# A change to a kernel

A Trainium2 kernel in raw Bass. Each change is traced through the code before it is run; then its result is given, and at the end why.

## The inputs

From the reference program:

~~~python
D_MODEL = 1024
BATCH = 1
SEQ = 512
DEPTH = 1
N_HEADS = 8
HEAD_DIM = 64
ATTN_WIDTH = N_HEADS * HEAD_DIM
KV_LATENT = 128
IDX_HEADS = 4
IDX_DIM = 32
TOPK_MAX = 256
Q_BLOCK = 128
ATTN_SCALE = HEAD_DIM ** -0.5
IDX_W_SCALE = (IDX_HEADS ** -0.5) * (IDX_DIM ** -0.5)
POOL_WINDOWS = (2, 4, 8, 16)
POOL_GROUPS = 4
POOL_GROUP_DIM = 128
POOL_WIDTH = POOL_GROUPS * POOL_GROUP_DIM
N_EXPERTS = 32
TOP_K = 4
D_FF = D_MODEL // 2
MOE_BLOCK = 512
SWIGLU_LIMIT = 7.0
SWIGLU_ALPHA = 1.702
RMS_EPS = 1e-6
COL_WIDTHS = (ATTN_WIDTH, KV_LATENT, IDX_HEADS * IDX_DIM, IDX_DIM, IDX_HEADS, POOL_WIDTH, D_MODEL, D_MODEL)
IN_WIDTH = sum(COL_WIDTHS)
SPLIT_OFFSETS = tuple(int(v) for v in np.cumsum(COL_WIDTHS)[:-1])
kernel_name = 'hybrid_dsa_pool_moe_adaln'
_drawn_inputs = setup_inputs
def setup_inputs(seed: int = 0) -> dict:
    key = jax.random.key(seed)
    ks = jax.random.split(key, 24)
    f32 = jnp.float32
    nrm = lambda k, shp, s: jax.random.normal(k, shp, f32) * s
    D = D_MODEL
    return {
        'x': nrm(ks[0], (BATCH, SEQ, D), 1.0),
        'c': nrm(ks[1], (BATCH, D), 1.0),
        'norm1_g': 1.0 + nrm(ks[2], (DEPTH, D), 0.05),
        'norm2_g': 1.0 + nrm(ks[3], (DEPTH, D), 0.05),
        'w_ada': nrm(ks[4], (DEPTH, D, 6 * D), 0.5 * D ** -0.5),
        'b_ada': nrm(ks[5], (DEPTH, 6 * D), 0.02),
        'w_in': nrm(ks[6], (DEPTH, D, IN_WIDTH), D ** -0.5),
        'kv_norm_g': 1.0 + nrm(ks[7], (DEPTH, KV_LATENT), 0.05),
        'w_uk': nrm(ks[8], (DEPTH, KV_LATENT, N_HEADS, HEAD_DIM), HEAD_DIM ** -0.5),
        'w_uv': nrm(ks[9], (DEPTH, KV_LATENT, N_HEADS, HEAD_DIM), KV_LATENT ** -0.5),
        'w_pool': nrm(ks[10], (DEPTH, POOL_GROUPS, POOL_GROUP_DIM, POOL_GROUP_DIM), POOL_GROUP_DIM ** -0.5),
        'pool_scale': 1.0 + nrm(ks[11], (DEPTH, POOL_WIDTH), 0.1),
        'w_a_up': nrm(ks[12], (DEPTH, ATTN_WIDTH, D), ATTN_WIDTH ** -0.5),
        'w_b_up': nrm(ks[13], (DEPTH, POOL_WIDTH, D), POOL_WIDTH ** -0.5),
        'w_out': nrm(ks[14], (DEPTH, D, D), D ** -0.5),
        'w_router': nrm(ks[15], (DEPTH, D, N_EXPERTS), D ** -0.5),
        'b_router': nrm(ks[16], (DEPTH, N_EXPERTS), 0.01),
        'w_gu': nrm(ks[17], (DEPTH, N_EXPERTS, D, 2 * D_FF), D ** -0.5),
        'b_gu': nrm(ks[18], (DEPTH, N_EXPERTS, 2 * D_FF), 0.02),
        'w_down': nrm(ks[19], (DEPTH, N_EXPERTS, D_FF, D), D_FF ** -0.5),
        'b_down': nrm(ks[20], (DEPTH, N_EXPERTS, D), 0.02),
        'final_g': 1.0 + nrm(ks[21], (D,), 0.05),
    }
def setup_inputs(seed=0):
    import zlib
    import numpy as np
    out = dict(_drawn_inputs(seed))
    spreads = {}
    factors = {'norm1_g': 2.991,
     'kv_norm_g': 4.879,
     'b_router': 11.006,
     'b_gu': 8.0,
     'b_down': 23.288,
     'norm2_g': 2.769}
    for name, (base, spread) in spreads.items():
        noise = np.random.default_rng([zlib.crc32(name.encode()), seed]).standard_normal(out[name].shape)
        drawn = base * np.exp(spread * noise) if base else spread * noise
        out[name] = __import__('jax').numpy.asarray(drawn.astype(out[name].dtype))
    for name, factor in factors.items():
        out[name] = (out[name] * factor).astype(out[name].dtype)
    return out
~~~

## The kernel

This version passes the check below. Parts that the changes do not touch are left out, as marked.

~~~python
from contextlib import ExitStack
import concourse.bass as bass
from concourse import mybir
from concourse.alu_op_type import AluOpType as ALU
F32 = mybir.dt.float32
BF16 = mybir.dt.bfloat16
F32R = mybir.dt.float32r
U32 = mybir.dt.uint32
ACT = mybir.ActivationFunctionType
AX = mybir.AxisListType
P = 128
T, D = 512, 1024
C = T // P
KD = D // P
H, HD = 8, 64
# ... lines 16 to 22 left out
NE, TOPK, DFF = 32, 4, 512
# ... lines 24 to 39 left out
CH = 512
# ... lines 41 to 43 left out
def trunk(nc, x, c, norm1_g, norm2_g, w_ada, b_ada, w_in, kv_norm_g, w_uk, w_uv, w_pool, pool_scale,
# ... lines 45 to 47 left out
    with ctx:
        def sb(name, shape, dt=F32):
            return ctx.enter_context(nc.sbuf_tensor(name, shape, dt))
        def sem(name):
            return ctx.enter_context(nc.semaphore(name))
        h2_dram = nc.dram_tensor("h2_rows", (T, HX), F32).ap()
        y_dram = nc.dram_tensor("moe_rows", (T, D), F32).ap()
# ... lines 55 to 60 left out
        T3 = sb("T3", [P, 3, T])
# ... lines 62 to 66 left out
        ident = sb("ident", [P, P])
        ones = sb("ones", [P, P])
        iota = sb("iota", [P, P], BF16)
# ... lines 70 to 88 left out
        wts = sb("wts", [P, C, NE])
        wth = sb("wth", [P, C, NE])
        rankm = sb("rankm", [P, C, NE])
        ixa = sb("ixa", [P, 2, NE])
# ... lines 93 to 99 left out
        ps = ctx.enter_context(nc.psum_tensor("ps", [P, 8, CH], F32))
# ... lines 101 to 104 left out
        parts.enter_context(nc.sbuf_tensor("parts_gap", [P, 4096], F32))
        h_lo = parts.enter_context(nc.sbuf_tensor("h_lo", [P, KD, T], F32R))
        parts.close()
        X = sb("X", [P, C, D])
        ring3 = sb("ring3", [P, 4096])
        ring = [ring012[:, 0, :], ring012[:, 1, :], ring012[:, 2, :], ring3[:, :]]
        early = ExitStack()
        hT = early.enter_context(nc.sbuf_tensor("hT", [P, KD, T], F32))
        area_b = early.enter_context(nc.sbuf_tensor("area_b", [P, 4096], F32))
        area_a = early.enter_context(nc.sbuf_tensor("area_a", [P, 4096], F32))
        early.close()
        late = sb("late", [P, 4, T])
# ... lines 117 to 134 left out
        g2b = attn[:, 3072:4096]
# ... lines 136 to 143 left out
        ukT = area_b[:, 512:1024].rearrange("p (i t) -> p i t", i=4)
# ... lines 145 to 152 left out
        lgT = T3[0:NE, 2, :]
# ... lines 154 to 160 left out
        braw = T3[0:3 * NE, 0:2, :].rearrange("p a t -> p (a t)")
# ... lines 162 to 164 left out
        Y = mix[:, 1024:3072].rearrange("p (b d) -> p b d", b=2)
        gt = mix[0:slots, 3072:3584]
        up1 = mix[0:slots, 3584:4096]
# ... lines 168 to 180 stand in the diff
            return w_in[0, :, at:at + width].rearrange("(k p) n -> p k n", p=P)
        PIECES = ([("a", j, ada_piece(j)) for j in range(4)]
                  + [("tok", 0, in_piece(COL_TOK, TOKW)), ("q", 0, in_piece(COL_Q, AW))]
                  + [("a", 4, ada_piece(4)), ("a", 5, ada_piece(5)), ("pool", 0, in_piece(COL_POOL, PW))]
                  + [("a", 6, ada_piece(6)), ("a", 7, ada_piece(7)), ("gb", 0, in_piece(COL_GB, CH))]
                  + [("a", 8, ada_piece(8)), ("a", 9, ada_piece(9)), ("gb", 1, in_piece(COL_GB + CH, CH))]
                  + [("a", 10, ada_piece(10)), ("a", 11, ada_piece(11))]
                  + [("wb", 0, w_b_up[0].rearrange("(k p) n -> p k n", p=P))]
                  + [("ga", i, in_piece(COL_GA + i * CH, CH)) for i in range(2)]
                  + [("wa", 0, w_a_up[0].rearrange("(k p) n -> p k n", p=P))]
                  + [("wo", i, w_out[0, :, i * CH:(i + 1) * CH].rearrange("(k p) n -> p k n", p=P))
                     for i in range(2)])
        FR = 4
        slot_of = [n if n < FR else (n - FR) % 3 for n in range(len(PIECES))]
        before = [None if n < FR else max(m for m in range(n) if slot_of[m] == slot_of[n])
                  for n in range(len(PIECES))]
        NFP = len(PIECES)
# ... lines 198 to 207 left out
        JOBS = ([("sv", 0, "D")]
# ... lines 209 to 239 left out
        for ch in range(C):
# ... lines 241 to 243 left out
            if ch > 1:
                JOBS += [("rout", ch - 2, "A")]
        JOBS += [("rout", 2, "A"), ("h2T", 6, "A"), ("h2T", 7, "A"), ("rout", 3, "A"), ("rt", 0, "D"), ("rank", 0, "D"),
                 ("ix", 0, "D"), ("ix", 1, "D")]
        number = {(k, i): n for n, (k, i, _) in enumerate(JOBS)}
        emptied = [sum(1 for j in JOBS[:n + 1] if j[2] == JOBS[n][2]) for n in range(len(JOBS))]
        def bank(kind, i=0):
            return ps[:, number[kind, i] % 8, :]
# ... lines 252 to 260 left out
        job_done = sem("job_done")
        by_act, by_vec = sem("by_act"), sem("by_vec")
        c_in, x_in, sv_in, kvg_in = sem("c_in"), sem("x_in"), sem("sv_in"), sem("kvg_in")
# ... lines 264 to 270 stand in the diff
        hT_ok = sem("hT_ok")
        ss2_ok = sem("ss2_ok")
        relu_used = sem("relu_used")
# ... lines 274 to 290 left out
        ta_done, actT_ok, dn_done, y_ok = sem("ta_done"), sem("actT_ok"), sem("dn_done"), sem("y_ok")
        y_added = sem("y_added")
# ... lines 293 to 296 left out
        ov_ta, ov_at, ov_dn, ov_y, ov_add = (sem("ov_" + n) for n in ("ta", "at", "dn", "y", "add"))
        ov_rk, ov_i1, ov_up, ov_wc = (sem("ov_" + n) for n in ("rk", "i1", "up", "wc"))
        OVER = (T - 1) // slots
# ... lines 300 to 305 stand in the diff
        def spread(row, n=D):
            return row.rearrange("(o n) -> o n", o=1).broadcast_to([P, n])
        def expert_pieces(e):
            gu = w_gu[0, bass.ds(e, 1), :, :].rearrange("a (k p) n -> p (a k) n", p=P)
            dn = w_down[0, bass.ds(e, 1), :, :].rearrange("a (k p) n -> p (a k) n", p=P)
            return gu[:, :, 0:DFF], gu[:, :, DFF:2 * DFF], dn
        SG, SU, SD = FR - 1, slot_of[NFP - 3], (slot_of[NFP - 2], slot_of[NFP - 1])
# ... lines 313 to 318 stand in the diff
            n = place[kind, i]
            eng.wait_ge(piece_in[slot_of[n]], 16 * (slot_of[:n + 1].count(slot_of[n])))
        BLOCKS = [(kind, m) for kind, count in (("q", 4), ("pool", PG), ("gb", KD), ("ga", KD)) for m in range(count)]
# ... lines 322 to 326 left out
        def merged_part(k, a):
            return wb_flat[:, buffer_of(("merged", k)), a, 0:T]
        def w_out_part(k, a):
            return wb_flat[:, buffer_of(("merged", k)), a, T:T + CH]
        def buffer_of(kb):
            return turn_no[kb] % 2
        def buffer_free(eng, kb):
            if turn_no[kb] >= 2:
# ... lines 335 to 337 left out
                else:
                    eng.wait_ge(job_done, number[kind, m] + 1)
# ... lines 340 to 348 left out
        def _(sp):
            sp.dma_start(cnd[:, 0, :], c[0, :].rearrange("(p k) -> p k", k=KD)).then_inc(c_in, 16)
            sp.dma_start(X[:, :, :], rows(x[0])).then_inc(x_in, 16)
            sp.dma_start(sv[0:16, :], b_ada[0, 0:2 * D].rearrange("(r n) -> r n", n=P)).then_inc(sv_in, 16)
            sp.dma_start(sv[16:24, :], norm1_g[0].rearrange("(r n) -> r n", n=P)).then_inc(sv_in, 16)
            sp.dma_start(sv[24:28, :], pool_scale[0].rearrange("(r n) -> r n", n=P)).then_inc(sv_in, 16)
            def used(n):
                kind, i, _ = PIECES[n]
                if kind == "a":
                    sp.wait_ge(acc_ok, i + 1)
                elif kind in ("wb", "wa"):
                    sp.wait_ge(u_lo_ok, KD if kind == "wb" else 2 * KD)
                elif kind in ("q", "pool", "gb", "ga"):
                    sp.wait_ge(b_lo_ok, block_no[LAST_JOB[kind, i]] + 1)
                else:
                    sp.wait_ge(job_done, number[LAST_JOB[kind, i]] + 1)
            for n, (kind, i, src) in enumerate(PIECES):
                if n >= FR:
                    used(before[n])
                sp.dma_start(piece(kind, i), src).then_inc(piece_in[slot_of[n]], 16)
                if n == 3:
                    sp.dma_start(kvgb[:, :], spread(kv_norm_g[0], LAT)).then_inc(kvg_in, 16)
                if n == 5:
                    sp.dma_start(wr[:, :, :], w_router[0].rearrange("(k p) n -> p k n", p=P)).then_inc(wr_in, 16)
                    sp.dma_start(br[:, :], b_router[0].rearrange("(e o) -> e o", o=1)).then_inc(wr_in, 16)
            sp.wait_ge(job_done, number["ga", KD - 1] + 1)
            for ch in range(C):
                sp.dma_start(X[:, ch, :], rows(x[0])[:, ch, :]).then_inc(x_back[ch], 16)
            srcs = expert_pieces(0)
            for j, slot, dst in ((1, SU, up_w), (0, SG, gate_w), (2, SD[0], down_w[0])):
                if j:
                    used(NFP - 4 + j)
                else:
                    sp.wait_ge(job_done, number["out", 2 * C - 2] + 1)
                sp.dma_start(dst, srcs[j]).then_inc(piece_in[slot], 16)
            def load_gate(e):
                sp.wait_ge(lo_ok, e * 2 * GP - GP)
                sp.dma_start(gate_w, expert_pieces(e)[0]).then_inc(piece_in[SG], 16)
            def load_rest(e, b, first=False, last=False):
                if first:
                    used(NFP - 1)
                    sp.dma_start(down_w[b], expert_pieces(e)[2]).then_inc(piece_in[SD[b]], 16)
                sp.wait_ge(lo_ok, e * 2 * GP)
                sp.dma_start(up_w, expert_pieces(e)[1]).then_inc(piece_in[SU], 16)
                if not last:
                    load_gate(e + 1)
                if not first:
                    sp.wait_ge(dn_done, e - 1)
                    sp.dma_start(down_w[b], expert_pieces(e)[2]).then_inc(piece_in[SD[b]], 16)
            load_gate(1)
            load_rest(1, 1, first=True)
            with sp.Fori(1, NE // 2 - 1) as i:
                load_rest(i * 2, 0)
                load_rest(i * 2 + 1, 1)
# ... lines 403 to 409 stand in the diff
                with sp.Fori(0, OVER) as r:
                    with sp.Fori(0, NE) as e:
                        sp.wait_ge(ov_go, r * NE + e + 1)
                        for d_, s_ in zip((gate_w, up_w, down_w[0]), expert_pieces(e)):
                            sp.dma_start(d_, s_).then_inc(ov_w, 16)
            sp.wait_ge(moe_done, 1)
            for ch in range(C):
                sp.dma_start(Yin[:, ch, :], rows(y_dram)[:, ch, :]).then_inc(y_in[ch], 16)
            for ch in range(C):
                sp.wait_ge(res_ok, ch + 1)
                sp.dma_start(rows(out[0])[:, ch, :], res[:, ch, :]).then_inc(out_done, 16)
            sp.wait_ge(out_done, 16 * C)
        @block.gpsimd
        def _(pool):
            chain = [0]
            def link(ins):
                chain[0] += 1
                ins.then_inc(pool_chain, 1)
                pool.wait_ge(pool_chain, chain[0])
# ... lines 429 to 431 left out
            link(nc.gpsimd.memset(ident[:, :], 0.0))
            link(nc.gpsimd.affine_select(out=ident[:, :], in_=ident[:, :], compare_op=ALU.not_equal, fill=1.0,
# ... lines 434 to 480 left out
            for g, w in enumerate(WINDOWS):
                block_low(block_no["pool", g] + 2)
                pool.wait_ge(by_act, emptied[number["pool", g]])
                if g == 0:
                    pool.wait_ge(job_done, number["qlat", H - 1] + 1)
                src, span, n = apad[:, g, :], 1, 0
                while span < w:
                    dst = win[:, n % 2, :]
                    link(nc.gpsimd.tensor_tensor(dst[:, PAD:PAD + T], src[:, PAD:PAD + T],
                                                 src[:, PAD - span:PAD - span + T], ALU.add))
                    src, span, n = dst, 2 * span, n + 1
                link(nc.gpsimd.tensor_tensor(dT[:, g, 0:PAD], src[:, PAD:2 * PAD], icnt[:, g, :], ALU.mult))
                link(nc.gpsimd.tensor_scalar(dT[:, g, PAD:T], src[:, 2 * PAD:PAD + T], 1.0 / w, 0.0,
                                             ALU.mult, ALU.add))
                nc.gpsimd.tensor_tensor(dT[:, g, :], dT[:, g, :], apad[:, g, PAD:PAD + T],
                                        ALU.subtract).then_inc(d_ok, 1)
            pool.wait_ge(select_ok, 1)
            pool.wait_ge(job_done, number["z", PG - 1] + 1)
# ... lines 499 to 504 left out
            pool.wait_ge(job_done, number["V", C - 1] + 1)
# ... lines 506 to 511 left out
            link(nc.gpsimd.tensor_copy(b3[2 * NE:3 * NE, :], bres[2 * NE:3 * NE, :]))
            link(nc.gpsimd.tensor_tensor(braw[2 * NE:3 * NE, :], bres[2 * NE:3 * NE, :],
                                         b3[2 * NE:3 * NE, :], ALU.subtract))
# ... lines 515 to 524 stand in the diff
                               ada_half[half]).then_inc(row_out, 16)
            pool.wait_ge(row_out, 32)
            pool.dma_start(g1b, spread(ada_dram[0])).then_inc(rows_in, 16)
            pool.dma_start(sh2b, spread(ada_dram[1])).then_inc(rows_in, 16)
            pool.dma_start(A2b, spread(ada_dram[2])).then_inc(rows_in, 16)
            pool.dma_start(n2b, spread(norm2_g[0])).then_inc(rows_in, 16)
            pool.wait_ge(job_done, number["A", KD - 1] + 1)
            link(nc.gpsimd.memset(XG[:, :, :], 0.0))
# ... lines 533 to 538 stand in the diff
            pool.dma_start(rows(h2_dram)[:, :, D:HX], wth[:, :, :]).then_inc(wt_out, 16)
            last_row = pool.to_reg(T - 1)
            def gather(b, done):
# ... lines 542 to 544 left out
            def scatter(b, which, done):
                pool.indirect_dma_start(out=y_dram, in_=Y[0:slots, b, :], in_offset=None,
                                        out_offset=bass.IndirectOffsetOnAxis(ap=which, axis=0),
                                        bounds_check=last_row, oob_is_err=False,
                                        compute_op=ALU.add).then_inc(done, 16)
            pool.wait_ge(h2_out, 16 * C)
            pool.wait_ge(wt_out, 16)
            pool.wait_ge(idx_ok, 1)
# ... lines 553 to 559 stand in the diff
            def gather_ahead(e, b):
                wait_apart(wc_ok, e + 1)
                nc.gpsimd.tensor_copy(iug[:, b:b + 1], idx[:, bass.ds(e + 2, 1)]).then_inc(iug_ok, 1)
                wait_apart(iug_ok, e + 1)
                gather(b, xg_in[b])
            def add_rows(e, b, first=False):
                if not first:
                    wait_apart(y_added, e * 16)
                nc.gpsimd.tensor_copy(ius[:, b:b + 1], idx[:, bass.ds(e, 1)]).then_inc(ius_ok, 1)
                pool.wait_ge(ius_ok, e + 1)
                wait_apart(y_ok, e + 1)
                scatter(b, ius[0:slots, b:b + 1], y_added)
            gather_ahead(0, 0)
            gather_ahead(1, 1)
            add_rows(0, 0, first=True)
            with pool.Fori(1, NE // 2 - 1) as i:
                gather_ahead(i * 2, 0)
                add_rows(i * 2 - 1, 1)
                gather_ahead(i * 2 + 1, 1)
                add_rows(i * 2, 0)
# ... lines 580 to 591 stand in the diff
                with pool.Fori(0, OVER) as r:
                    with pool.Fori(0, NE) as e:
                        n = r * NE + e
# ... lines 595 to 602 left out
        def _(act):
            chain = [0]
            def link(ins):
                chain[0] += 1
                ins.then_inc(act_chain, 1)
                act.wait_ge(act_chain, chain[0])
            def job(kind, i=0):
                act.wait_ge(job_done, number[kind, i] + 1)
# ... lines 611 to 622 left out
            for i in range(8):
                ch, half = i // 2, i % 2
                nc.scalar.activation(hT[:, 4 * half:4 * half + 4, ch * P:(ch + 1) * P],
                                     job("xT", i).rearrange("p (k t) -> p k t", k=4), ACT.Copy).then_inc(by_act, 1)
# ... lines 627 to 631 left out
            def block_high(n):
# ... lines 633 to 636 left out
                nc.scalar.activation(wb_hl[:, buffer_of(BLOCKS[n]), 0, :, :], block_w(n), ACT.Copy).then_inc(b_hi_ok, 1)
# ... lines 638 to 645 left out
            nc.scalar.activation(ukT[:, :, :].rearrange("p a l -> p (a l)"), job("uk"), ACT.Copy).then_inc(by_act, 1)
            for ch in range(C):
                nc.scalar.activation(T3[:, :, ch * P:(ch + 1) * P],
                                     job("tr", ch)[:, 0:3 * P].rearrange("p (a t) -> p a t", a=3),
                                     ACT.Copy).then_inc(by_act, 1)
# ... lines 651 to 659 left out
            def up_high(kind, m):
                front_came(act, "wb" if kind == "B" else "wa")
                buffer_free(act, (kind, m))
                nc.scalar.activation(wb_hl[:, buffer_of((kind, m)), 0, 0:PG, :], up_w_block(kind, m),
                                     ACT.Copy).then_inc(u_hi_ok, 1)
            index_chunk(1)
            for i in range(4):
                nc.scalar.activation(qT[:, i, :], job("q", i), ACT.Copy).then_inc(by_act, 1)
                block_high(block_no["q", i] + 2)
            for h in range(H):
                nc.scalar.activation(q_latT[:, h, :], job("qlat", h), ACT.Copy).then_inc(by_act, 1)
            index_chunk(2)
            for g in range(PG):
                nc.scalar.activation(apad[:, g, PAD:PAD + T], job("pool", g), ACT.Copy).then_inc(by_act, 1)
# ... lines 674 to 688 left out
            for g in range(NGR):
                ch, hh = g // 2, g % 2
                n = P * (ch + 1)
                for i in range(4):
                    src = job("PT", 4 * g + i)
                    nc.scalar.activation(pT[:, 0:ch + 1, i, :], src[:, 0:n].rearrange("p (s q) -> p s q", q=P),
                                         ACT.Copy).then_inc(by_act, 1)
                if g == NGR - 1:
                    act.wait_ge(job_done, number["L", 4 * NGR - 1] + 1)
# ... lines 698 to 704 left out
                nc.scalar.activation(o_latT[:, 4 * hh:4 * hh + 4, :].rearrange("p h q -> p (h q)"),
                                     job("O", g), ACT.Copy).then_inc(by_act, 1)
# ... lines 707 to 713 left out
                if hh:
                    nc.scalar.activation(oT[:, :, ch * P:(ch + 1) * P],
                                         job("V", ch).rearrange("p (a q) -> p a q", a=4),
                                         ACT.Copy).then_inc(by_act, 1)
# ... lines 718 to 721 left out
            act.wait_ge(job_done, number["B", KD - 1] + 1)
# ... lines 723 to 725 left out
            for m in range(KD):
                src = job("ga", m)
                if m >= 2:
                    act.wait_ge(by_vec, emptied[number["A", m - 2]])
# ... lines 730 to 732 left out
            def weights_high(e, up, first=False):
                came(act, SU if up else SG, e)
                w = up_w if up else gate_w
                for j in range(GP):
                    if not first:
                        act.wait_ge(granule_used, e * 2 * GP + (up * GP + j - NG + 1))
                    nc.scalar.activation(whl[:, j % NG, 0, :, :], w[:, j * GK:(j + 1) * GK, :],
                                         ACT.Copy).then_inc(hi_ok, 1)
            for k in range(KD):
                front_came(act, "wo", 0)
                act.wait_ge(by_vec, emptied[number["A", k]])
                buffer_free(act, ("merged", k))
                nc.scalar.activation(merged_part(k, 0), mT[:, k, :], ACT.Copy)
                nc.scalar.activation(w_out_part(k, 0), piece("wo", 0)[:, k, :], ACT.Copy).then_inc(o_hi_ok, 1)
            def h2T_copy(ch):
                for half in range(2):
                    nc.scalar.activation(h2T[:, 4 * half:4 * half + 4, ch * P:(ch + 1) * P],
                                         job("h2T", 2 * ch + half).rearrange("p (k t) -> p k t", k=4),
                                         ACT.Copy).then_inc(by_act, 1)
            def logits(ch):
                act.wait_ge(wr_in, 32)
                nc.scalar.activation(lgT[:, ch * P:(ch + 1) * P], job("rout", ch)[0:NE, 0:P], ACT.Identity,
                                     bias=br[:, 0:1]).then_inc(by_act, 1)
            for ch in range(C):
                act.wait_ge(by_vec, emptied[number["out", 2 * ch + 1]])
                link(nc.scalar.activation(sq, X[:, ch, :], ACT.Square, accum_out=ss3[:, ch:ch + 1]))
# ... lines 759 to 765 left out
            h2T_copy(C - 1)
            logits(C - 1)
            act.wait_ge(nm_ok, 1)
# ... lines 769 to 775 stand in the diff
                nc.scalar.activation(xgT[:, 4:8, :], turned(5), ACT.Copy).then_inc(ok, 1)
            def rows_high(e):
                act.wait_ge(tx_done, e + 1)
                nc.scalar.activation(xhl[:, 0, 0:4, :], turned(4), ACT.Copy)
                nc.scalar.activation(xhl[:, 0, 4:8, :], turned(5), ACT.Copy).then_inc(xh_ok, 1)
# ... lines 781 to 783 left out
            def token_weights(e, b):
                nc.scalar.activation(WC[0:slots, b:b + 1], XG[0:slots, b, bass.ds(e + D, 1)], ACT.Copy).then_inc(wc_ok, 1)
            def actT_copy(e):
                act.wait_ge(ta_done, e + 1)
                nc.scalar.activation(actT[:, :, :], turned(6), ACT.Copy).then_inc(actT_ok, 1)
            def expert(e, b, last=False):
# ... lines 790 to 795 left out
                if not last:
                    act.wait_ge(y_ok, e)
# ... lines 798 to 807 left out
            expert(2, 0)
            with act.Fori(1, NE // 2 - 1) as i:
# ... lines 810 to 816 stand in the diff
                with act.Fori(0, OVER) as r:
                    with act.Fori(0, NE) as e:
                        n = r * NE + e
# ... lines 820 to 824 left out
                        nc.scalar.activation(actT[:, :, :], turned(6), ACT.Copy).then_inc(ov_at, 1)
                        nc.scalar.activation(WC[0:slots, 0:1], XG[0:slots, 0, bass.ds(e + D, 1)], ACT.Copy).then_inc(ov_wc, 1)
            act.wait_ge(ss_ok, 1)
            link(nc.scalar.activation(ss4[:, 0:1], eps, ACT.Sqrt))
            for ch in range(C):
                act.wait_ge(x2_ok, ch + 1)
                link(nc.scalar.activation(res[:, ch, :], X[:, ch, :], ACT.Square, accum_out=ss4[:, ch:ch + 1]))
# ... lines 832 to 834 left out
        def _(dve):
            chain = [0]
            def link(ins):
                chain[0] += 1
                ins.then_inc(dve_chain, 1)
                dve.wait_ge(dve_chain, chain[0])
            def job(kind, i=0):
                dve.wait_ge(job_done, number[kind, i] + 1)
# ... lines 843 to 850 left out
            v.tensor_copy(svT[:, :], job("sv")[:, 0:28]).then_inc(by_vec, 1)
            def ada(j):
                front_came(dve, "a", j)
                if j == 8:
                    dve.wait_ge(job_done, number["z", PG - 1] + 1)
# ... lines 856 to 869 left out
            v.scalar_tensor_tensor(out=A1, in0=A1, scalar=1.0, in1=svT[:, 16:24], op0=ALU.add,
                                   op1=ALU.mult).then_inc(by_vec, 1)
            dve.wait_ge(by_vec, emptied[number["adac", 0]])
            dve.wait_ge(by_act, emptied[number["xT", 7]])
            for k in range(KD):
                v.tensor_scalar(hT[:, k, :], hT[:, k, :], A1[:, k:k + 1], sh1c[:, k:k + 1], ALU.mult,
                                ALU.add).then_inc(hT_ok, 1)
# ... lines 877 to 881 left out
            for ch in range(C):
                b_ = job("tok", ch)
                dve.wait_ge(ss2_ok, ch + 1)
                if ch >= 2:
                    dve.wait_ge(job_done, number["tr", ch - 2] + 1)
# ... lines 887 to 892 left out
                v.tensor_scalar(wi[:, ch, :], b_[:, 2 * P + IDIM:2 * P + IDIM + IH], IDX_SCALE, None,
                                ALU.mult).then_inc(by_vec, 1)
            dve.wait_ge(by_vec, emptied[number["tok", C - 1]])
# ... lines 896 to 1040 left out
            def x1_half(ch, half):
                b_ = job("out", 2 * ch + half)
                sl = slice(half * CH, (half + 1) * CH)
# ... lines 1044 to 1083 left out
            v.tensor_scalar(rankm[:, :, :], rankm[:, :, :], -1.0, None, ALU.add).then_inc(by_vec, 1)
            dve.wait_ge(by_vec, emptied[number["rank", 0]])
# ... lines 1086 to 1091 left out
            def gate_limit(e):
                dve.wait_ge(granule_used, e * 2 * GP + GP)
                v.tensor_scalar(gt, ps[0:slots, 0, :], LIMIT, None, ALU.min).then_inc(gt_ok, 1)
# ... lines 1095 to 1100 left out
            for g in range(NE // OHE):
# ... lines 1102 to 1104 left out
                v.tensor_tensor(oh[g % 2], iota[:, 0:slots].rearrange("p (a b s) -> p a b s", a=1, b=1)
                                .broadcast_to([P, OHE, C, slots]),
                                places.rearrange("p e (c o) -> p e c o", o=1).broadcast_to([P, OHE, C, slots]),
                                ALU.is_equal).then_inc(oh_ok, 1)
# ... lines 1109 to 1123 left out
            def weighted(e, b, reused=True):
                dve.wait_ge(dn_done, e + 1)
                dve.wait_ge(wc_ok, e + 1)
                if reused:
                    dve.wait_ge(y_added, e * 16 - 16)
                for half in range(2):
                    sl = slice(half * CH, (half + 1) * CH)
# ... lines 1131 to 1133 left out
                last.then_inc(y_ok, 1)
            def expert(e, first=False, last=False):
# ... lines 1136 to 1141 left out
                v.tensor_scalar(up1, ps[0:slots, 1, :], LIMIT, -LIMIT, ALU.min, ALU.max).then_inc(up_ok, 1)
                dve.wait_ge(up_ok, e + 1)
                v.scalar_tensor_tensor(out=up1, in0=up1, scalar=1.0, in1=gt, op0=ALU.add,
                                       op1=ALU.mult).then_inc(prod_ok, 1)
# ... lines 1146 to 1149 left out
                v.scalar_tensor_tensor(out=av, in0=th, scalar=1.0, in1=up1, op0=ALU.add,
                                       op1=ALU.mult).then_inc(av_ok, 1)
# ... lines 1152 to 1154 left out
            dve.wait_ge(g2_in, 16)
# ... lines 1156 to 1160 left out
            with dve.Fori(1, NE // 2 - 1) as i:
                expert(i * 2 + 1)
# ... lines 1163 to 1168 stand in the diff
            most = dve.value_load(cmaxi[0:1, 0:1], min_val=0, max_val=T)
            with dve.If(most > slots):
                with dve.Fori(0, OVER) as r:
                    v.tensor_scalar(rankm[:, :, :], rankm[:, :, :], -float(slots), None, ALU.add).then_inc(ov_rk, 1)
                    dve.wait_ge(ov_rk, r + 1)
                    dve.sem_inc(dve_steps, 1)
                    with dve.Fori(0, NE) as e:
                        n = r * NE + e
                        dve.wait_ge(ov_go, n + 1)
                        for ch in range(C):
                            last = v.tensor_scalar(oh[0][:, 0, ch, :], iota[:, 0:slots], rankm[:, ch, bass.ds(e, 1)], None,
                                                   ALU.is_equal)
                        last.then_inc(ov_oh, 1)
                        dve.wait_ge(ov_ix, n + 1)
                        b_ = ps[:, 7, :]
                        v.tensor_scalar(ixa[:, 0, 0:1], b_[:, 2:3], -NOWHERE, NOWHERE, ALU.mult, ALU.add)
                        v.tensor_scalar(ixa[:, 1, 0:1], b_[:, 0:1], float(P), None, ALU.mult).then_inc(ov_i1, 1)
                        dve.wait_ge(ov_i1, n * 2 + 1)
                        v.tensor_tensor(ixa[:, 1, 0:1], b_[:, 1:2], ixa[:, 1, 0:1], ALU.add).then_inc(ov_i1, 1)
                        dve.wait_ge(ov_i1, n * 2 + 2)
                        v.tensor_tensor(iug[:, 0:1], ixa[:, 0, 0:1], ixa[:, 1, 0:1], ALU.add).then_inc(ov_idx, 1)
                        dve.wait_ge(ov_gu, n * 2 + 1)
                        v.tensor_scalar(gt, ps[0:slots, 0, :], LIMIT, None, ALU.min).then_inc(ov_gt, 1)
                        dve.wait_ge(ov_gu, n * 2 + 2)
                        v.tensor_scalar(up1, ps[0:slots, 1, :], LIMIT, -LIMIT, ALU.min, ALU.max).then_inc(ov_up, 1)
                        dve.wait_ge(ov_up, n * 2 + 1)
                        v.scalar_tensor_tensor(out=up1, in0=up1, scalar=1.0, in1=gt, op0=ALU.add,
                                               op1=ALU.mult).then_inc(ov_up, 1)
                        dve.wait_ge(ov_up, n * 2 + 2)
                        dve.wait_ge(ov_th, n + 1)
                        v.scalar_tensor_tensor(out=av, in0=th, scalar=1.0, in1=up1, op0=ALU.add,
                                               op1=ALU.mult).then_inc(ov_av, 1)
                        dve.wait_ge(ov_wc, n + 1)
                        dve.wait_ge(ov_dn, n + 1)
                        for half in range(2):
                            sl = slice(half * CH, (half + 1) * CH)
                            last = v.scalar_tensor_tensor(out=Y[0:slots, 0, sl], in0=ps[0:slots, 2 + half, :],
# ... lines 1206 to 1219 stand in the diff
                link(v.reciprocal(rstd4[:, ch:ch + 1], ss4[:, ch:ch + 1]))
                v.scalar_tensor_tensor(out=res[:, ch, :], in0=X[:, ch, :], scalar=rstd4[:, ch:ch + 1], in1=fgb,
# ... lines 1222 to 1228 stand in the diff
            result(C - 1)
        @block.tensor
        def _(pe):
            mm = nc.tensor.matmul
            def start(kind, i=0):
                n = number[kind, i]
                if n >= 8:
                    pe.wait_ge(by_act if JOBS[n - 8][2] == "A" else by_vec, emptied[n - 8])
# ... lines 1237 to 1240 left out
            def chain(out_, pairs, done=None, by=1, start_=True):
                for n, (a, b) in enumerate(pairs):
                    last = mm(out_, a, b, start=(n == 0 and start_), stop=(n == len(pairs) - 1))
# ... lines 1244 to 1246 left out
            def emptied_by(kind, i=0):
                n = number[kind, i]
                pe.wait_ge(by_act if JOBS[n][2] == "A" else by_vec, emptied[n])
            pe.wait_ge(consts, 1)
            pe.wait_ge(sv_in, 48)
            nc.tensor.transpose(start("sv")[:, 0:28], sv[:, :], ident[0:28, 0:28]).then_inc(job_done, 1)
            for i in range(8):
# ... lines 1254 to 1259 left out
                last.then_inc(job_done, 1)
# ... lines 1261 to 1266 left out
            last.then_inc(job_done, 1)
            w = have("tok")
            for ch in range(C):
# ... lines 1270 to 1273 left out
                last.then_inc(job_done, 1)
# ... lines 1275 to 1278 left out
            last.then_inc(job_done, 1)
            for ch in range(C):
# ... lines 1281 to 1284 left out
                nc.tensor.transpose(b_[:, 2 * P:3 * P], qk[:, ch % 2, P:2 * P], ident[:, :]).then_inc(job_done, 1)
            def index_chunk(ch):
                emptied_by("tr", C - 1)
                for h in range(IH):
                    b_ = start("idx", 4 * ch + h)
                    r = slice(IDIM * h, IDIM * (h + 1))
                    mm(b_[:, 0:P * (ch + 1)], qiT[r, ch * P:(ch + 1) * P], kiT[r, 0:P * (ch + 1)], start=True,
                       stop=True, tile_position=(IDIM * h, 0)).then_inc(job_done, 1)
# ... lines 1293 to 1303 left out
            for h in range(H):
# ... lines 1305 to 1307 left out
                mm(b_, ukT[r, h // 2, :], qT[r, h // 2, :], start=True, stop=True,
                   tile_position=(HD * (h % 2), 0)).then_inc(job_done, 1)
# ... lines 1310 to 1480 left out
            def down(w, done):
                for half in range(2):
                    for k in range(KF):
                        last = mm(ps[0:slots, 2 + half, :], actT[:, k, :], w[:, k, half * CH:(half + 1) * CH],
                                  start=(k == 0), stop=(k == KF - 1))
                last.then_inc(done, 1)
            def expert(e, b, half_e, first=False, last=False):
# ... lines 1488 to 1494 left out
                if not first:
# ... lines 1496 to 1498 left out
                    if not isinstance(e, int) or e > 1:
                        pe.wait_ge(y_ok, e - 1)
# ... lines 1501 to 1506 left out
                expert(i * 2, 0, i)
                expert(i * 2 + 1, 1, i)
# ... lines 1509 to 1515 stand in the diff
            pe.wait_ge(y_ok, NE - 1)
            came(pe, SD[1], NE // 2 - 1)
            down(down_w[1], dn_done)
            most = pe.value_load(cmaxi[0:1, 0:1], min_val=0, max_val=T)
            with pe.If(most > slots):
                with pe.Fori(0, OVER) as r:
                    with pe.Fori(0, NE) as e:
                        n = r * NE + e
                        pe.wait_ge(ov_oh, n + 1)
                        for ch in range(C):
                            last = mm(ps[0:slots, 7, 0:3], oh[0][:, 0, ch, :], tokid[:, ch, :], start=(ch == 0), stop=(ch == C - 1))
# ... lines 1527 to 1534 left out
                        turn_act(ov_ta)
                        pe.wait_ge(ov_at, n + 1)
                        down(down_w[0], ov_dn)
# ... lines 1538 to 1549 stand in the diff
def kernel(**inputs):
    import numpy as _np
    import concourse.bacc as _bacc
# ... lines 1553 to 1560 left out
    args.append(nc.dram_tensor("out_0_dram", (1, T, D), F32, kind="ExternalOutput").ap())
# ... lines 1562 to 1564 left out
~~~

## The check

Each version is built for the chip and then run in the instruction-level simulator with its race detector on. The run must end, and the outputs must be finite and agree with the reference within bounds. A version can fail by a data race, a semaphore race, a deadlock, NaN or inf, wrong values, a read of memory that it has not written, or a refusal by the build. The simulator fills memory that was never written with NaN and refuses most reads of bytes that still belong to an earlier tile.

## Change 1, to the kernel above

~~~diff
--- before.py
+++ after.py
@@ -168,13 +168,11 @@
         th = attn[0:slots, 512:1024]
         av = attn[0:slots, 1024:1536]
         actT = attn[:, 1536:1536 + KF * slots].rearrange("p (k s) -> p k s", k=KF)
-        wtT = T3[0:NE, 0, :]
-        bdn = late[0:NE, 0:2, :]
+        combine = late[:, 0, :]
+        place31 = late[0:slots, 1, 0:C]
+        bdn = Y[P - NE:P, 1, :]
         fgb = late[:, 2:4, :].rearrange("p a t -> p (a t)")
-        YB_BANKS = (0, 1, 4, 5, 6, 7, 2, 3)
-        Yin = ring[0].rearrange("p (c d) -> p c d", c=C)
-        res = ring[1].rearrange("p (c d) -> p c d", c=C)
-        zero = area_b[:, 0:512]
+        Yin = X
         def ada_piece(j):
             return w_ada[0, :, j * CH:(j + 1) * CH].rearrange("(p k) n -> p k n", k=KD)
         def in_piece(at, width):
@@ -264,7 +262,7 @@
         uk_in, uv_in, pool_in, wr_in, bg_in = (sem("uk_in"), sem("uv_in"), sem("pool_in"),
                                                sem("wr_in"), sem("bg_in"))
         brow_in, row_out, rows_in, g2_in = sem("brow_in"), sem("row_out"), sem("rows_in"), sem("g2_in")
-        h2_out, wt_out, zero_out = sem("h2_out"), sem("wt_out"), sem("zero_out")
+        h2_out, wt_out, y_begun = sem("h2_out"), sem("wt_out"), sem("y_begun")
         consts, cnt_ok, icnt_ok = sem("consts"), sem("cnt_ok"), sem("icnt_ok")
         th_c = sem("th_c")
         ss_ok, rstd_ok, xn_ok = sem("ss_ok"), sem("rstd_ok"), sem("xn_ok")
@@ -300,6 +298,7 @@
         moe_done, bd_ok, bd_in, fg_in = sem("moe_done"), sem("bd_ok"), sem("bd_in"), sem("fg_in")
         y_in = [sem(f"y_in{i}") for i in range(C)]
         wtT_done, wtT_ok, yb_done = sem("wtT_done"), sem("wtT_ok"), sem("yb_done")
+        place_ok, onehot_ok = sem("place_ok"), sem("onehot_ok")
         x2_ok, ss4_ok, res_ok, out_done = sem("x2_ok"), sem("ss4_ok"), sem("res_ok"), sem("out_done")
         def rows(dram):
             return dram.rearrange("(c p) d -> p c d", p=P)
@@ -313,6 +312,7 @@
         gate_w, up_w = (ring[s].rearrange("p (k n) -> p k n", k=KD) for s in (SG, SU))
         down_w = [ring[s].rearrange("p (k n) -> p k n", k=KF) for s in SD]
         front_of = [slot_of.count(s) for s in range(FR)]
+        res = ring[SU].rearrange("p (c d) -> p c d", c=C)
         def came(eng, slot, n):
             eng.wait_ge(piece_in[slot], n * 16 + 16 * (front_of[slot] + 1))
         def front_came(eng, kind, i=0):
@@ -403,7 +403,7 @@
             load_rest(NE - 2, 0)
             load_rest(NE - 1, 1, last=True)
             sp.wait_ge(job_done, number["rout", C - 1] + 1)
-            sp.dma_start(bdn, b_down[0].rearrange("e (a n) -> e a n", a=2)).then_inc(bd_in, 16)
+            sp.dma_start(bdn, b_down[0]).then_inc(bd_in, 16)
             sp.dma_start(fgb, spread(final_g)).then_inc(fg_in, 16)
             most = sp.value_load(cmaxi[0:1, 0:1], min_val=0, max_val=T)
             with sp.If(most > slots):
@@ -515,10 +515,6 @@
             nc.gpsimd.tensor_copy(b3[2 * NE:3 * NE, :], braw[2 * NE:3 * NE, :]).then_inc(b3_ok, 1)
             pool.wait_ge(b3_ok, 1)
             pool.wait_ge(zo_lo_ok, 1)
-            link(nc.gpsimd.memset(zero, 0.0))
-            yz = y_dram.rearrange("(p a) (b n) -> p (a b) n", a=T // P, n=CH)
-            for j in range(8):
-                pool.dma_start(yz[:, j, :], zero).then_inc(zero_out, 16)
             pool.wait_ge(by_vec, emptied[number["row", 11]])
             for half in range(2):
                 pool.dma_start(ada_dram.rearrange("r (a n) -> r a n", a=2)[:, half, :],
@@ -533,6 +529,8 @@
             for ch in range(C):
                 pool.wait_ge(h2_ok, ch + 1)
                 pool.dma_start(rows(h2_dram)[:, ch, 0:D], h2[:, ch, :]).then_inc(h2_out, 16)
+                pool.wait_ge(by_vec, emptied[number["out", 2 * ch + 1]])
+                pool.dma_start(rows(y_dram)[:, ch, :], X[:, ch, :]).then_inc(y_begun, 16)
             pool.wait_ge(ss3_ok, C)
             pool.dma_start(g2b, spread(ada_dram[3])).then_inc(g2_in, 16)
             pool.wait_ge(wt_ok, 1)
@@ -553,7 +551,7 @@
             for b in range(2):
                 link(nc.gpsimd.tensor_copy(iug[:, b:b + 1], idx[:, b:b + 1]))
                 gather(b, xg_in[b])
-            pool.wait_ge(zero_out, 16 * 8)
+            pool.wait_ge(y_begun, 16 * C)
             def wait_apart(s_, value):
                 pool.wait_ge(s_, value)
                 pool.sem_inc(pool_steps, 1)
@@ -580,12 +578,10 @@
             add_rows(NE - 3, 1)
             pool.wait_ge(bd_in, 16)
             pool.wait_ge(g2_in, 16)
-            nc.gpsimd.tensor_tensor(bdn, bdn, g2b[0:NE, :].rearrange("e (a n) -> e a n", a=2),
-                                    ALU.mult).then_inc(bd_ok, 1)
+            nc.gpsimd.tensor_tensor(bdn, bdn, g2b[P - NE:P, :], ALU.mult).then_inc(bd_ok, 1)
             pool.wait_ge(bd_ok, 1)
             add_rows(NE - 2, 0)
-            add_rows(NE - 1, 1)
-            pool.wait_ge(y_added, 16 * NE)
+            pool.wait_ge(y_added, 16 * (NE - 1))
             most = pool.value_load(cmaxi[0:1, 0:1], min_val=0, max_val=T)
             with pool.If(most > slots):
                 pool.sem_inc(ov_go, 1)
@@ -769,7 +765,6 @@
             for ch in range(C):
                 nc.scalar.activation(ex[:, ch, :], lg[:, ch, 0:NE], ACT.Exp, bias=nm1[:, ch:ch + 1]).then_inc(ex_ok, 1)
             act.wait_ge(h2_out, 16 * C)
-            act.wait_ge(zero_out, 16 * 8)
             weights_high(0, 0, first=True)
             def xgT_copy(ok):
                 nc.scalar.activation(xgT[:, 0:4, :], turned(4), ACT.Copy)
@@ -810,7 +805,7 @@
                 expert(i * 2 + 1, 1)
                 expert(i * 2 + 2, 0)
             act.wait_ge(wtT_done, 1)
-            nc.scalar.activation(wtT, ps[0:NE, 7, :], ACT.Copy).then_inc(wtT_ok, 1)
+            nc.scalar.activation(combine[P - NE:P, :], ps[P - NE:P, 7, :], ACT.Copy).then_inc(wtT_ok, 1)
             expert(NE - 1, 1, last=True)
             most = act.value_load(cmaxi[0:1, 0:1], min_val=0, max_val=T)
             with act.If(most > slots):
@@ -1163,6 +1158,16 @@
                 weighted(i * 2, 0)
                 expert(i * 2 + 2)
                 weighted(i * 2 + 1, 1)
+            dve.wait_ge(job_done, number["rout", C - 1] + 1)
+            for ch in range(C):
+                last = v.scalar_tensor_tensor(out=place31[:, ch:ch + 1], in0=ixa[0:slots, 0, NE - 1:NE], scalar=-float(P * ch),
+                                              in1=ixa[0:slots, 1, NE - 1:NE], op0=ALU.add, op1=ALU.add)
+            last.then_inc(place_ok, 1)
+            dve.wait_ge(place_ok, 1)
+            for ch in range(C):
+                last = v.tensor_scalar(combine[0:slots, ch * P:(ch + 1) * P], iota[0:slots, :], place31[:, ch:ch + 1],
+                                       None, ALU.is_equal)
+            last.then_inc(onehot_ok, 1)
             expert(NE - 1, last=True)
             weighted(NE - 2, 0)
             weighted(NE - 1, 1)
@@ -1206,14 +1211,6 @@
                                                           scalar=WC[0:slots, 0:1], in1=g2b[0:slots, sl],
                                                           op0=ALU.mult, op1=ALU.mult)
                         last.then_inc(ov_y, 1)
-            def bias_rows(ch):
-                for half in range(2):
-                    sl = slice(half * CH, (half + 1) * CH)
-                    dve.wait_ge(yb_done, 2 * ch + half + 1)
-                    last = v.tensor_tensor(X[:, ch, sl], X[:, ch, sl], ps[:, YB_BANKS[2 * ch + half], :], ALU.add)
-                link(last)
-            for ch in range(C):
-                bias_rows(ch)
             dve.wait_ge(fg_in, 16)
             def result(ch):
                 dve.wait_ge(ss4_ok, ch + 1)
@@ -1222,7 +1219,9 @@
                                        op0=ALU.mult, op1=ALU.mult).then_inc(res_ok, 1)
             for ch in range(C):
                 dve.wait_ge(y_in[ch], 16)
-                v.tensor_tensor(X[:, ch, :], X[:, ch, :], Yin[:, ch, :], ALU.add).then_inc(x2_ok, 1)
+                dve.wait_ge(yb_done, ch + 1)
+                v.tensor_tensor(X[:, ch, :].rearrange("p (a n) -> p a n", a=2), ps[:, 2 * ch:2 * ch + 2, :],
+                                Yin[:, ch, :].rearrange("p (a n) -> p a n", a=2), ALU.add).then_inc(x2_ok, 1)
                 if ch:
                     result(ch - 1)
             dve.wait_ge(x2_ok, C)
@@ -1509,7 +1508,8 @@
             expert(NE - 2, 0, NE // 2 - 1)
             pe.wait_ge(wt_ok, 1)
             for ch in range(C):
-                last = nc.tensor.transpose(ps[0:NE, 7, ch * P:(ch + 1) * P], wts[:, ch, :], ident[:, :])
+                last = mm(ps[P - NE:P, 7, ch * P:(ch + 1) * P], wts[:, ch, :], ident[:, :], start=True, stop=True,
+                          tile_position=(0, P - NE))
             last.then_inc(wtT_done, 1)
             expert(NE - 1, 1, NE // 2 - 1, last=True)
             pe.wait_ge(actT_ok, NE)
@@ -1538,12 +1538,13 @@
                 pe.wait_ge(ov_y, OVER * NE)
             pe.wait_ge(wtT_ok, 1)
             pe.wait_ge(bd_ok, 1)
-            for ch in range(C):
-                if ch == C - 1:
-                    pe.wait_ge(y_ok, NE)
+            pe.wait_ge(onehot_ok, 1)
+            pe.wait_ge(y_ok, NE)
+            for ch in range(C):
                 for half in range(2):
-                    mm(ps[:, YB_BANKS[2 * ch + half], :], wtT[:, ch * P:(ch + 1) * P], bdn[:, half, :], start=True,
-                       stop=True).then_inc(yb_done, 1)
+                    last = mm(ps[:, 2 * ch + half, :], combine[:, ch * P:(ch + 1) * P], Y[:, 1, half * CH:(half + 1) * CH],
+                              start=True, stop=True)
+                last.then_inc(yb_done, 1)
 _INS = ['x', 'c', 'norm1_g', 'norm2_g', 'w_ada', 'b_ada', 'w_in', 'kv_norm_g', 'w_uk', 'w_uv', 'w_pool',
         'pool_scale', 'w_a_up', 'w_b_up', 'w_out', 'w_router', 'b_router', 'w_gu', 'b_gu', 'w_down', 'b_down',
         'final_g']
~~~

### Trace

1. The hunks in order.
 - Views: `combine = late[:, 0, :]`, `place31 = late[0:slots, 1, 0:C]`, `bdn = Y[P - NE:P, 1, :]`, `Yin = X`; `wtT`, `YB_BANKS` and `zero` are removed.
 - `zero_out` becomes `y_begun`; `place_ok` and `onehot_ok` are new; `res = ring[SU]`.
 - SP loads `b_down[0]` into `bdn`.
 - Pool drops the zero fill, sends X to `y_dram`, waits `y_begun` 64, scales the new `bdn`, drops `add_rows(NE - 1, 1)` and waits 16*31.
 - ACT drops its `zero_out` wait and copies PSUM rows 96..127 of bank 7.
 - DVE builds a one-hot and drops `bias_rows`; its final add reads two banks.
 - PE replaces the transposes with matmuls at column 96 and multiplies `combine` by `Y[:, 1]`.

2. Arithmetic of the new scheme. `y_dram` starts as X (x1), and experts 0..30 are scattered onto it. PE adds combine.T @ Y[:,1]. Rows 0..slots-1 of `combine` select expert 31's rows, and rows 96..127 hold the routing weights against b_down*g2. The final `X = ps + Yin` therefore has x1, 31 experts, expert 31 and the biases, each once. Any overflow rows go through `Y[0:slots, 0]` into DRAM as before.

3. Do the two row ranges tile 128? They do only if slots is 96. The assignment of `slots` is left out. A smaller value would leave unwritten K rows; a larger one would overlap `bdn`. The printed lines do not decide it. The split at `P - NE` is consistent with 96, and that remains the main residual risk.

4. Is the one-hot right? The overflow branch prints the form: ixa[:,0] = NOWHERE*(1-count), ixa[:,1] = P*chunk + row. Their sum is the token, or NOWHERE. For token 300 and ch=2, place is 0-256+300=44, which matches iota 44. For ch=1 it is 172 and for ch=3 it is -84, so neither matches. An empty slot gives NOWHERE-128*ch. NOWHERE must exceed `last_row` 511 for the scatter to skip it, so ch=3 gives at least 128: no match. All compared values are exact, and bf16 iota holds 0..127 exactly. The main-path fill of ixa is left out. Overflow overwrites only column 0, later than `place31`.

5. Are empty slots finite in Y? `XG` is memset to 0.0 and gathers skip out-of-range rows, so such slots hold zeros or old finite rows. `weighted` writes all of `Y[0:slots, b]`. Zero times finite adds nothing.

6. Operand rules. The weights' matmul has K=128, M=32, N=128 and output partitions 96..127 with `tile_position=(0, P - NE)`. The Trainium skill's TensorE page makes the output's start partition the column tile, and 96 is allowed. Multiplying by `ident` gives wts.T. Each column range is a single start=True group; clearing bits in the bank leaves the previous ranges' data intact. The ACT copy stays on partitions 96..127. The final DVE add has one PSUM input and one SBUF input, a fp32 output and two adjacent banks: legal. The two ixa inputs both start at partition 0. `mix`'s dtype line is left out; the scatter from Y into an F32 tensor and fp32-style use of Y show no conflict.

7. `X` as source and landing place. Pool waits `by_vec, emptied[number["out", 2 * ch + 1]]`, the same wait ACT uses before squaring X[:, ch, :], so the x1 chunk is complete. `pool.wait_ge(y_begun, 16 * C)` is 64, the full count of four DMAs, before any scatter-add. X is next written by SP after `moe_done`, which follows that wait on Pool. Earlier ACT and DVE reads of X precede h2, hence the gathers and scatters. The DMA back to X is covered by `y_in[ch]`.

8. Counts of `y_added`. Scatters are now 0..30, total 496. DVE's `weighted(31)` waits 31*16-16=480, reachable. Pool's last wait is 496, reachable. `add_rows(30)` waits 480, `ius_ok` 31 and `y_ok` 31. No printed wait asks for 512. The hidden overflow lines have their own `ov_add`.

9. Removing `add_rows(31)` also removes Pool's wait for y_ok 32 before `ov_go`. Can SP overwrite weights of expert 31? After ov_go it writes gate_w, up_w and down_w[0]. Pool still has y_ok 31. DVE's order is `expert(NE - 1, last=True)` and then `weighted(NE - 2, 0)`, and expert(31) consumed gate and up results from banks 0 and 1. So granules of 31 were used before y_ok 31, and gate_w and up_w had been converted. down_w[0] belongs to expert 30, finished by dn_done 31. down_w[1] is untouched. XG and Y buffer 0 are likewise done through scatter 30. PE's banks 2 and 3 in overflow come after `ov_oh`, which DVE issues after `weighted(31)`. That opening closes.

10. Removed `zero_out` wait on ACT: it guarded area_b columns 0..511 being read by the zero DMAs. Those DMAs are gone, so nothing is left to guard.

11. `bdn` in mix columns 2048..3071, rows 96..127. SP issues it after `load_rest(NE - 1, 1, last=True)`, with lo_ok 31*2*GP and dn_done 30, far past the front phases. `gt` and `up1` sit at columns 3072 and above. Y writes and scatters use rows 0..slots-1. Pool waits `bd_in` and `g2_in`, and g2b covers all partitions. PE waits `bd_ok`. No cycle appears: bd_in needs dn_done 30, not scatter 30.

12. `combine` in late. Previously only rows 0..31 of late chunks 0 and 1 were reused; now rows up to 127 of chunk 0 are. DVE waits rout C-1, and ACT's write follows wtT_done. Late's other aliases are left out, so a MoE-time alias there cannot be excluded; nothing printed uses one. `fgb` has chunks 2 and 3, and `place31` is in chunk 1.

13. PSUM at the end: banks 2ch and 2ch+1. `wtT_ok` frees bank 7, and `y_ok` NE frees 0..3. PE's own `actT_ok` NE, with ACT in order, frees 4..6; overflow has `ov_y`. yb_done rises once per ch after the second half, and TensorE completes matmuls in order. DVE's `yb_done, ch + 1` matches: 1 for banks 0 and 1, 4 for banks 6 and 7. PE is then on different banks.

14. `res`: there are 23 pieces, so NFP-3=20 and slot (20-4)%3=1. `ring[SU]` is ring 1, the same place as before. Its up_w readers end before x2_ok, since PE waited y_ok 32 and any overflow.

15. Weighing: no certain fault was found. The riskiest new access is PE's full 128-row read of `combine` and `Y[:, 1]`; `onehot_ok`, `wtT_ok`, `bd_ok` and `y_ok, NE` close its ordering, and its coverage rests on the unseen slots being 96. Expected: the version passes.

Verdict before the run: it passes the check (chance of passing: 80 in 100).

### Result

The version failed with a data race.

~~~text
RaceCondition: Serialization hazard (Pool instruction with Q7 core 6 reading SBUF partitions 96-111 then Pool instruction with Q7 core 0 reading SBUF partitions 96-111): the earlier instruction completes at semaphore $189 >= 480 and engine Pool has only waited for $189 >= 464 when the current instruction issues; two Q7 cores both reading, or both writing, the same 16 SBUF partitions at the same time can corrupt data and hang the Pool engine (seen on trn2 hardware). Make the Pool engine wait for the earlier instruction's completion before it issues the current one.
Earlier instruction:
I-561 :  PL DMACopy out=[dt.float32@moe_rows_set:[[1024, 512], [1, 1024]]] in=[dt.float32@mix_set+2048:[[4096, 96], [1, 1024]], dt.uint32@ius_set+1:[[2, 96], [1, 1]], R[Pool_val_511_463]] queue=qPoolDynamic mode=Copy oob_is_err=False cce_op=AluOpType.add single_packet=False ant_dge_precooked=False  update:S[y_added]+=16
Current instruction:
I-564 :  PL TensorTensor wait:S[g2_in]>=16 out=[dt.float32@mix_set+395264:[[4096, 32], [1, 1024]]] in=[dt.float32@mix_set+395264:[[4096, 32], [1, 1024]], dt.float32@attn_set+500736:[[5184, 32], [1, 1024]]] op=AluOpType.mult  update:S[bd_ok]++1
~~~

## Trying a fix

The message names the scatter of expert 29, `add_rows(NE - 3, 1)`: it reads `Y[0:slots, 1]` and ends at `y_added` 480, while Pool has waited only for 464, the wait inside that call. Next comes the bias multiply. The change moved `bdn` to partitions 96..127, and Pool counts its cores from the operand's start, so core 0 takes 96-111, which the checker gives to core 6 for the scatter. On rows 0..31 the cores agreed. A repair must finish the earlier Pool work before the multiply. A wait for 480 would cover scatter 29. After `add_rows(NE - 2, 0)` and `pool.wait_ge(y_added, 16 * (NE - 1))`, scatters 0..30 are complete, and `y_ok` 31 follows DVE's `expert(NE - 1, last=True)`, which needs the gather of expert 31.

~~~diff
--- before.py
+++ after.py
@@ -577,10 +577,10 @@
                 add_rows(i * 2, 0)
             add_rows(NE - 3, 1)
+            add_rows(NE - 2, 0)
+            pool.wait_ge(y_added, 16 * (NE - 1))
             pool.wait_ge(bd_in, 16)
             pool.wait_ge(g2_in, 16)
             nc.gpsimd.tensor_tensor(bdn, bdn, g2b[P - NE:P, :], ALU.mult).then_inc(bd_ok, 1)
             pool.wait_ge(bd_ok, 1)
-            add_rows(NE - 2, 0)
-            pool.wait_ge(y_added, 16 * (NE - 1))
             most = pool.value_load(cmaxi[0:1, 0:1], min_val=0, max_val=T)
             with pool.If(most > slots):
~~~

Pool now waits for 496 on `y_added` before the multiply, so no scatter is in flight, and the `bd_ok` wait after it keeps core 0's work apart from what follows. The count is reachable with 31 scatters. PE needs `bd_ok` only after its overflow branch, and Pool raises it before its own, so no cycle arises. What remains is a fault hidden behind the first, chiefly an unseen alias of `late` or the left-out fill of `ixa`. Chance of passing: 80 in 100.

The patched version passed the check.

The pass confirms that finishing scatters 0..30 before the multiply clears the hazard; the patched version was not run on a chip. It cures the fault, giving up the multiply's overlap with scatter 29. A wait for `16 * (NE - 2)` ahead of the multiply would cover the reported pair, untested. "A repair must finish" is too strong: without a Q7 core in the multiply the pair vanishes. That `expert(NE - 1, last=True)` needs the gather rests on left-out lines.

## Why change 1 failed

In a Pool compute instruction the Q7 cores are counted from the operand's start partition, and two cores must not both read, or both write, the same 16 partitions at once. The message states the second half. Before the change the multiply started at partition 0, so each group kept its core although the scatter was equally unawaited. The hazard is real on trn2, so a chip is exposed; not run there.

The trace in hindsight. Step 11 went wrong. It closed the new multiply with "Pool waits `bd_in` and `g2_in`, and g2b covers all partitions", which orders the operands' loads but not Pool against its own unfinished scatter. Disjoint bytes, scatter rows 0..95 against `bdn` rows 96..127, do not suffice. Step 6, on operand rules, passed over this Pool instruction.

The printed code showed the danger: the multiply on `g2b[P - NE:P, :]` directly follows `add_rows(NE - 3, 1)`. Step 8 rightly gave 480 as the wait of `add_rows(30)`, but did not note that it stands after the multiply. The patched version puts the multiply after that call and after the wait for 496.

Step 3's open question is settled by the message: `slots` is 96.

To carry over. When a change moves a Pool compute operand to another start partition, recount which Q7 core serves each group of 16, and check that Pool has waited for completion of every preceding instruction, indirect DMAs included, in which a different core reads, or writes, the same group as well, even when the bytes are disjoint.
